# A change to a kernel

A Trainium2 kernel in Tile for eight cores. Each change is traced through the code before it is run; then its result is given, and at the end why.

## The inputs

From the reference program:

~~~python
D_MODEL = 2048
BATCH = 1
SEQ = 256
DEPTH = 1
PLE_DIM = 256
SC_WIDTH = D_MODEL // 2
SC_KERNEL = 3
CF_WIDTH = D_MODEL // 2
CF_KERNEL = 31
GLA_HEADS = 4
GLA_KEY_DIM = D_MODEL // 2
GLA_VAL_DIM = D_MODEL
GLA_DK = GLA_KEY_DIM // GLA_HEADS
GLA_DV = GLA_VAL_DIM // GLA_HEADS
GLA_GATE_RANK = 16
GLA_GATE_NORMALIZER = 16.0
GLA_CHUNK = 64
D_FF = -(-8 * D_MODEL // (3 * 256)) * 256
EPS = 1e-6
IN_SPLITS = (SC_WIDTH, SC_WIDTH, SC_WIDTH,
             CF_WIDTH, CF_WIDTH,
             GLA_KEY_DIM, GLA_KEY_DIM, GLA_VAL_DIM,
             GLA_VAL_DIM, GLA_GATE_RANK,
             D_MODEL, D_MODEL, D_MODEL)
IN_COLS = sum(IN_SPLITS)
kernel_name = "hybrid_conv_conformer_gla_trunk"
_drawn_inputs = setup_float32
def setup_float32(seed: int = 0) -> dict:
    key = jax.random.key(0)
    ks = jax.random.split(key, 24)
    nrm = lambda k, shape, scale: jax.random.normal(k, shape, jnp.float32) * scale
    gain = lambda k, shape: 1.0 + 0.05 * jax.random.normal(k, shape, jnp.float32)
    L = DEPTH
    return {
        "x": nrm(ks[0], (BATCH, SEQ, D_MODEL), 1.0),
        "p": nrm(ks[1], (DEPTH, BATCH, SEQ, PLE_DIM), 1.0),
        "g_mix": gain(ks[2], (L, D_MODEL)),
        "w_in": nrm(ks[3], (L, D_MODEL, IN_COLS), D_MODEL ** -0.5),
        "sc_conv_w": nrm(ks[4], (L, SC_KERNEL, SC_WIDTH), SC_KERNEL ** -0.5),
        "sc_conv_b": nrm(ks[5], (L, SC_WIDTH), 0.01),
        "w_sc_out": nrm(ks[6], (L, SC_WIDTH, D_MODEL), SC_WIDTH ** -0.5),
        "cf_conv_w": nrm(ks[7], (L, CF_KERNEL, CF_WIDTH), CF_KERNEL ** -0.5),
        "cf_conv_b": nrm(ks[8], (L, CF_WIDTH), 0.01),
        "cf_ln_g": gain(ks[9], (L, CF_WIDTH)),
        "cf_ln_b": nrm(ks[10], (L, CF_WIDTH), 0.01),
        "w_cf_out": nrm(ks[11], (L, CF_WIDTH, D_MODEL), CF_WIDTH ** -0.5),
        "w_gla_gk": nrm(ks[12], (L, GLA_GATE_RANK, GLA_KEY_DIM), GLA_GATE_RANK ** -0.5),
        "b_gla_gk": nrm(ks[13], (L, GLA_KEY_DIM), 0.01),
        "g_gla_norm": gain(ks[14], (L, GLA_DV)),
        "w_gla_out": nrm(ks[15], (L, GLA_VAL_DIM, D_MODEL), GLA_VAL_DIM ** -0.5),
        "w_o": nrm(ks[16], (L, D_MODEL, D_MODEL), D_MODEL ** -0.5),
        "g_ffn": gain(ks[17], (L, D_MODEL)),
        "w_gate_up": nrm(ks[18], (L, D_MODEL, 2 * D_FF), D_MODEL ** -0.5),
        "w_down": nrm(ks[19], (L, D_FF, D_MODEL), D_FF ** -0.5),
        "g_ple": gain(ks[20], (L, D_MODEL)),
        "w_ple_gate": nrm(ks[21], (L, D_MODEL, D_MODEL), D_MODEL ** -0.5),
        "w_ple": nrm(ks[22], (L, PLE_DIM, D_MODEL), PLE_DIM ** -0.5),
        "g_final": gain(ks[23], (D_MODEL,)),
    }
def setup_float32(seed=0):
    import zlib
    import numpy as np
    out = dict(_drawn_inputs(seed))
    spreads = {}
    factors = {'sc_conv_b': 21.535,
     'cf_conv_b': 8.0,
     'cf_ln_g': 3.468,
     'cf_ln_b': 33.236,
     'b_gla_gk': 8.0,
     'g_gla_norm': 4.379,
     'g_ple': 30.682,
     'g_ffn': 3.052}
    for name, (base, spread) in spreads.items():
        noise = np.random.default_rng([zlib.crc32(name.encode()), seed]).standard_normal(out[name].shape)
        drawn = base * np.exp(spread * noise) if base else spread * noise
        out[name] = __import__('jax').numpy.asarray(drawn.astype(out[name].dtype))
    for name, factor in factors.items():
        out[name] = (out[name] * factor).astype(out[name].dtype)
    return out
def setup_inputs():
    return {k: jnp.asarray(v).astype(jnp.bfloat16) for k, v in setup_float32(0).items()}
~~~

## The kernel

This version passes the check below. Parts that the changes do not touch are left out, as marked.

~~~python
import numpy as np
import concourse.bass as bass
from concourse import mybir
G8 = [list(range(8))]
BF = mybir.dt.bfloat16
F32 = mybir.dt.float32
ACT = mybir.ActivationFunctionType
ALU = mybir.AluOpType
AX = mybir.AxisListType
CORES = ("core_a", "core_b", "hbm")
PAIRS = ("core_a", "core_b")
D = 2048
T = 256
P = 128
KT = D // P
EPS = 1e-6
O_SCB, O_SCC, O_SCX, O_CFA, O_CFG = 0, 1024, 2048, 3072, 4096
O_Q, O_K, O_V, O_G, O_LR = 5120, 6144, 7168, 9216, 11264
O_MA, O_MB, O_MC = 11280, 13328, 15376
SUB = 32
RD = float(D) ** -0.5
NB = T // SUB
# ... lines 23 to 44 left out
ET = mybir.EngineType
ORDER = {ET.PE, ET.DVE, ET.Activation, ET.SP}
def kernel(tc, ins, outs):
    nc = tc.nc
    out = outs[0]
    V, S, PE, GP = nc.vector, nc.scalar, nc.tensor, nc.gpsimd
# ... lines 51 to 54 left out
    with ExitStack() as st:
# ... lines 56 to 59 left out
        pt = st.enter_context(tc.psum_pool(name="pt", bufs=2))
        est = ExitStack()
        ep = est.enter_context(tc.sbuf_pool(name="early", bufs=1))
        tpool = [est.enter_context(tc.sbuf_pool(name="tmpe", bufs=8))]
        nbuf = [4, 2]
        class _TP:
            def tile(self, shape, dt, name, bufs=None):
                n_ = int(np.prod(shape[1:])) * (4 if dt == F32 else 2)
                if bufs == 1:
                    return ep.tile(shape, dt, name=name)
                tag, nb = ("f16", 8) if n_ <= 16 else ("f512", nbuf[0]) if n_ <= 512 else ("f1k", nbuf[1])
                return tpool[0].tile(shape, dt, name=name, tag=tag, bufs=nb)
        tp = _TP()
        def win_slice(off, width, k0=0, k1=KT):
            return w_in[0, k0 * P:k1 * P, bass.ds(off, width)].rearrange("(k p) c -> p k c", p=P)
        def wload(dst, src):
            nc.sync.dma_start(out=dst, in_=src)
# ... lines 77 to 80 left out
        identb = cst.tile([P, P], BF, name="identb")
        rows1 = cst.tile([KT, P], BF, name="rows1")
        wgk = cst.tile([17, 256], BF, name="wgk")
        mask0 = cst.tile([P, 2 * P], BF, name="mask0")
        ident32 = cst.tile([P, P], F32, name="ident32")
        ones32 = cst.tile([P, P], F32, name="ones32")
        xe = ap_.tile([P, 4 * D], BF, name="xe")
# ... lines 88 to 97 left out
        onesb = cst.tile([P, P], BF, name="onesb")
        V.memset(onesb[:], 1.0)
        NBK = 4
        SB = T // NBK
        KW = NBK * T
        mhalf = cst.tile([P, 4], F32, name="mhalf")
        V.memset(mhalf[:], -0.5)
        Kp = ep.tile([P, 2, KW + T], BF, name="Kp")
        V.memset(Kp[:], 0.0)
        rows = cst.tile([64, P], BF, name="rows")
        R_ = {}
# ... lines 109 to 119 left out
        NR = n
        BIG = 12288
        def big(nm):
            return wp.tile([P, BIG], BF, name=nm, tag="big", bufs=5)
        def part(t, off, k, w):
            return t[:, off:off + k * w].rearrange("p (k c) -> p k c", c=w)
        bg0, bg1, bg2, bg3 = big("bg0"), big("bg1"), big("bg2"), big("bg3")
        wlr = cst.tile([P, KT, 16], BF, name="wlr")
# ... lines 128 to 133 left out
        def load_win(dst, off):
            for k0 in (0, 8):
                wload(dst[:, k0:k0 + 8, :], win_slice(off, dst.shape[2], k0, k0 + 8))
# ... lines 137 to 140 left out
        x_own = ep.tile([P, 2, 256], BF, name="x_own")
        p_sb = cst.tile([P, 2, 256], BF, name="p_sb")
        gfin = cst.tile([P, 256], BF, name="gfin")
        w_ple = cst.tile([P, 2, 256], BF, name="w_ple")
        def load_k16(t, src):
            for k0 in (0, 8):
                wload(t[:, k0:k0 + 8, :], src[0, k0 * P:(k0 + 8) * P, :].rearrange("(k p) c -> p k c", p=P))
        def gate(dst, src):
            V.tensor_copy(dst, src)
        bg4 = big("bg4")
        wo, wpg = part(bg4, 0, KT, 256), part(bg4, 4096, KT, 256)
        HV = [(0, P), (P, T)]
        def vc(nm, i=0):
            return vec[:, R_[nm] + i:R_[nm] + i + 1]
        def rsqrt(dst, ms):
            return GP.tensor_tensor(dst, ms, mhalf[:, 0:ms.shape[1]], ALU.pow)
        def allgather(dst, src, pat, stream):
            with tc.collective(replica_groups=G8, shared_outs=[dst], sems=1, stream=stream) as cc:
                inc = cc.remote_dma_broadcast_einops(dst, src, remote_sem=cc.sems[0], repeat=pat)
                cc.wait_inc(cc.sems[0], inc, acquire=[dst])
        ms_ctx = tc.manual_schedule(engines=ORDER)
        ms_ctx.__enter__()
        wps = pt.tile([P, P], F32, name="wps", tag="s0", bufs=1)
        for _ in range(56):
            PE.matmul(wps[:], lhsT=onesb[:], rhs=onesb[:], start=True, stop=True)
        gmix = cst.tile([P, KT], F32, name="gmix")
        hT = ep.tile([P, KT, T], BF, name="hT")
        ss = cst.tile([P, 2, 5], F32, name="ss")
        V.memset(ss[:, :, 4:5], EPS)
        r0 = cst.tile([P, 2], F32, name="r0")
        dgr = ep.tile([P, 2, P], BF, name="dgr")
        CK = 31
        gbuf = ap_.tile([P, 2, 2112], BF, name="gbuf")
        gflat = gbuf[:].rearrange("p a b -> p (a b)")
        dgw = gflat[:, 0:CK * P].rearrange("p (k c) -> p k c", c=P)
        rsm = tp.tile([P, 2], F32, name="rsm", bufs=1)
        HD = D // 2
        gm_ps = pt.tile([P, KT], BF, name="gm_ps", tag="t")
        PE.transpose(gm_ps[:], rows1[:], identb[:KT, :KT])
        def sq(h, q_):
            o = q_ * HD
            V.scalar_tensor_tensor(gflat[:, 0:HD // 2], x_sb[:, h, o:o + HD // 2], 1.0 / D, x_sb[:, h, o:o + HD // 2],
                                   ALU.mult, ALU.mult, accum_out=ss[:, h, q_ * 2:q_ * 2 + 1])
            S.activation(gflat[:, HD:HD + HD // 2], x_sb[:, h, o + HD // 2:o + HD], ACT.Square, scale=RD,
                         accum_out=ss[:, h, q_ * 2 + 1:q_ * 2 + 2])
        def rsum(h):
            V.tensor_reduce(rsm[:, h:h + 1], ss[:, h, :], AX.X, ALU.add)
            return rsqrt(r0[:, h:h + 1], rsm[:, h:h + 1])
        def diag(h):
            V.tensor_scalar(dgr[:, h, :], identb[:], r0[:, h:h + 1], None, ALU.mult)
        def trg(h, k0):
            tr = ps.tile([P, 4, P], F32, name="tr", tag="m")
            for j in range(4):
                PE.matmul(tr[:, j, :], lhsT=x_sb[:, h, (k0 + j) * P:(k0 + j + 1) * P], rhs=dgr[:, h, :],
                          start=True, stop=True)
            return tr
        def trv(h, k0, tr):
            if k0 % 8 == 0 or (h == 1 and k0 == 12):
                V.tensor_tensor(hT[:, k0:k0 + 4, h * P:(h + 1) * P], tr[:],
                                gmix[:, k0:k0 + 4].unsqueeze(2).to_broadcast([P, 4, P]), ALU.mult)
            else:
                for j in range(4):
                    S.activation(hT[:, k0 + j, h * P:(h + 1) * P], tr[:, j, :], ACT.Copy,
                                 scale=gmix[:, k0 + j:k0 + j + 1])
# ... lines 205 to 207 left out
        rsum(0)
        sq(1, 0)
        diag(0)
        trs = [trg(0, k0) for k0 in range(0, KT, 4)]
        sq(1, 1)
        pw_i = rsum(1)
        trv(0, 0, trs[0])
# ... lines 215 to 219 left out
        v_ps = pt.tile([P, 64], BF, name="v_ps", tag="t")
        PE.transpose(v_ps[:, :NR], rows[:NR, :], identb[:NR, :NR])
        vec = cst.tile([P, 64], F32, name="vec")
# ... lines 223 to 225 left out
        with tc.issue_after(getattr(pw_i, "ins", pw_i)):
            nc.gpsimd.dma_start(out=mask0[:], in_=ctab[:])
        def colmm(dst, w, c0):
            for k in range(KT):
                PE.matmul(dst, lhsT=w[:, k, c0:c0 + P], rhs=hT[:, k, :], start=(k == 0), stop=(k == KT - 1))
        def colmm2(w):
            z = ps.tile([P, 2, T], F32, name="zp", tag="m")
            for t_ in range(2):
                colmm(z[:, t_, :], w, t_ * P)
            return z
        V.tensor_copy(ident32[:], identb[:])
        lrT = cst.tile([17, T], BF, name="lrT")
        V.memset(lrT[:], 1.0)
        lp = ps.tile([16, T], F32, name="lp", tag="m")
        qkp = ps.tile([P, T], F32, name="qkp", tag="m")
        for a, b in HV:
            for k in range(KT):
                PE.matmul(lp[:, a:b], lhsT=wlr[:, k, :], rhs=hT[:, k, a:b], start=(k == 0), stop=(k == KT - 1))
            for k in range(KT):
                PE.matmul(qkp[:, a:b], lhsT=wqk[:, k, 0:P], rhs=hT[:, k, a:b], start=(k == 0), stop=(k == KT - 1))
        S.copy(lrT[0:16, :], lp[:])
        qkq = ps.tile([P, T], F32, name="qkq", tag="m")
        gp = pt.tile([P, 2, T], F32, name="gp", tag="t")
# ... lines 249 to 253 left out
        qkm = ep.tile([P, 2 * T], BF, name="qkm")
        S.copy(qkm[:, 0:T], qkp[:])
        S.copy(qkm[:, T:2 * T], qkq[:])
        rq = xe[:, 4096:8192].rearrange("p (r f) -> p r f", r=8)
        allgather(rq, qkm[:], "R p f -> S p R f", "qk")
        kz = ep.tile([P, 2, T], BF, name="kz")
# ... lines 260 to 264 left out
        load_win(wma, pid * 256 + O_MA)
        F2 = [P, 2, T]
        ab = ep.tile(F2, F32, name="ab")
        mn = ep.tile(F2, F32, name="mn")
        V.tensor_scalar(mn[:], gp[:], 0.0, None, ALU.min)
        V.scalar_tensor_tensor(ab[:], mn[:], 2.0, gp[:], ALU.mult, ALU.subtract)
        S.preload_act_table_set("natural_log_exp_and_others")
        S.activation(ab[:], ab[:], ACT.Exp)
        S.activation(ab[:], ab[:], ACT.Ln, bias=1.0)
        S.preload_act_table_set("exp_and_others")
        V.tensor_tensor(mn[:], mn[:], ab[:], ALU.subtract)
        zer = ep.tile([P, T], F32, name="zer")
        GP.memset(zer[:], 0.0)
        bcum = ep.tile(F2, F32, name="bcum")
        for t_ in range(2):
            V.tensor_tensor_scan(bcum[:, t_, :], mn[:, t_, :], zer[:], 0.0, ALU.add, ALU.add)
        b4 = bcum[:].rearrange("p t (b s) -> p (t b) s", s=SB)
        ctr = b4[:, :, SB // 2 - 1:SB // 2]
        dd = ep.tile([P, 2 * NBK, SB], F32, name="dd")
        V.tensor_tensor(dd[:], b4, ctr.to_broadcast([P, 2 * NBK, SB]), ALU.subtract)
        V.tensor_scalar(dd[:], dd[:], 960.0, -960.0, ALU.min, ALU.max)
        bc16 = cst.tile([P, 2 * NBK], F32, name="bc16")
        V.tensor_scalar(bc16[:], ctr.rearrange("p a o -> p (a o)"), 1.0 / 16, None, ALU.mult)
        for c0 in range(0, CK, 4):
            c1 = min(CK, c0 + 4)
            GP.tensor_tensor(dgw[:, c0:c1, :], identb[:].unsqueeze(1).to_broadcast([P, c1 - c0, P]),
                             vec[:, R_["cf_w"] + c0:R_["cf_w"] + c1].unsqueeze(2).to_broadcast([P, c1 - c0, P]), ALU.mult)
        vb = ep.tile([P, 2, 256], BF, name="vb")
        vp = ps.tile([P, 2, 256], F32, name="vp", tag="m")
        for h in range(2):
            for k in range(KT):
                PE.matmul(vp[:, h, :], lhsT=hT[:, k, h * P:(h + 1) * P], rhs=wv[:, k, :], start=(k == 0), stop=(k == KT - 1))
        S.copy(vb[:], vp[:])
        cgp = ps.tile([P, T], F32, name="cgp", tag="m")
        colmm(cgp[:], wcg, 0)
        csig = zer
        S.activation(csig[:], cgp[:], ACT.Tanh, scale=0.5)
        u_pad = ep.tile([P, CK - 1 + T], BF, name="u_pad")
        V.memset(u_pad[:, 0:CK - 1], 0.0)
        en = ep.tile([P, 2, NBK, SB], BF, name="en")
        S.activation(en[:].rearrange("p t b s -> p (t b s)"), dd[:].rearrange("p b s -> p (b s)"), ACT.Exp, scale=-1.0 / 16)
        eq = ep.tile(F2, BF, name="eq")
        S.activation(eq[:].rearrange("p t s -> p (t s)"), dd[:].rearrange("p b s -> p (b s)"), ACT.Exp, scale=1.0 / 16)
        V.tensor_copy(kz[:].rearrange("p t s -> p (t s)").unsqueeze(1), rq[:, bass.ds(head * 2 + 1, 1), :])
        Qp = ep.tile(F2, BF, name="Qp")
# ... lines 310 to 313 left out
        eb = ep.tile([P, 2, NBK, T], BF, name="eb")
        for B in range(1, NBK):
            w_ = B * SB
            for t_ in range(2):
                S.activation(eb[:, t_, B, :w_], bcum[:, t_, :w_], ACT.Exp, scale=-1.0 / 16,
                             bias=bc16[:, t_ * NBK + B:t_ * NBK + B + 1])
            V.tensor_tensor(Kp[:, :, B * T:B * T + w_], kz[:, :, :w_], eb[:, :, B, :w_], ALU.mult)
        V.tensor_scalar(csig[:], csig[:], 0.5, 0.5, ALU.mult, ALU.add)
        cap = ps.tile([P, T], F32, name="cap", tag="m")
        colmm(cap[:], wca, 0)
        V.tensor_tensor(u_pad[:, CK - 1:], cap[:], csig[:], ALU.mult)
        P0 = ep.tile([P, T], BF, name="P0")
        P1 = ep.tile([P, P], BF, name="P1")
        s0 = pt.tile([P, T], F32, name="s0", tag="s0", bufs=1)
        s1 = pt.tile([P, P], F32, name="s1", tag="s1", bufs=1)
# ... lines 329 to 332 left out
        HB = NBK // 2
        for B in range(HB, NBK):
            for t_ in range(2):
                PE.matmul(s1[:, (B - HB) * SB:(B - HB + 1) * SB], lhsT=Kp[:, t_, B * T + P:B * T + 2 * P],
                          rhs=Qp[:, t_, B * SB:(B + 1) * SB], start=(t_ == 0), stop=(t_ == 1))
        V.scalar_tensor_tensor(P0[:], s0[:], 1e30, mask0[:], ALU.min, ALU.mult)
        V.scalar_tensor_tensor(P1[:], s1[:], 1e30, mask0[:, 0:P], ALU.min, ALU.mult)
        sccp = ps.tile([P, T], F32, name="sccp", tag="m")
        colmm(sccp[:], wscc, 0)
        scc = tp.tile([P, T], F32, name="scc", bufs=1)
        S.copy(scc[:], sccp[:])
        oT = mn
        st6 = cst.tile([P, 6], F32, name="st6")
        sqo = ep.tile(F2, BF, name="sqo")
        op_ = ps.tile(F2, F32, name="op_", tag="m")
        for e in range(2):
            PE.matmul(op_[:, e, :], lhsT=vb[:, 0, e * P:(e + 1) * P], rhs=P0[:], start=True, stop=False)
            PE.matmul(op_[:, e, P:T], lhsT=vb[:, 1, e * P:(e + 1) * P], rhs=P1[:], start=False, stop=True)
        V.tensor_copy(oT[:], op_[:])
        S.activation(sqo[:].rearrange("p e t -> p (e t)"), op_[:].rearrange("p e t -> p (e t)"), ACT.Square)
        cv = ps.tile([P, T], F32, name="cv", tag="m")
        for j in range(CK):
            PE.matmul(cv[:], lhsT=dgw[:, j, :], rhs=u_pad[:, j:j + T], start=(j == 0), stop=(j == CK - 1))
        sp = pt.tile([P, 6], F32, name="sp", tag="t")
        for h in range(2):
            for e in range(2):
                PE.matmul(sp[:, 4 + h:5 + h], lhsT=sqo[:, e, h * P:(h + 1) * P], rhs=onesb[:, 0:1], start=(e == 0), stop=(e == 1))
        cacc = ep.tile([P, T], F32, name="cacc")
        cb = ep.tile(F2, BF, name="cb")
        V.tensor_scalar(cb[:, 0, :], cv[:], vc("cf_b"), None, ALU.add)
        S.activation(cb[:, 1, :], cv[:], ACT.Square, bias=vc("cf_b"))
        V.tensor_scalar(cacc[:], cv[:], vc("cf_b"), None, ALU.add)
        scxp = ps.tile([P, T], F32, name="scxp", tag="m")
        for k in range(KT):
            PE.matmul(scxp[:], lhsT=wscx[:, k, :], rhs=hT[:, k, :], start=(k == 0), stop=(k == KT - 1))
            if k == 7:
                for h in range(2):
                    for q_ in range(2):
                        PE.matmul(sp[:, q_ * 2 + h:q_ * 2 + h + 1], lhsT=cb[:, q_, h * P:(h + 1) * P], rhs=onesb[:, 0:1], start=True, stop=True)
                V.tensor_copy(st6[:], sp[:])
        stg = ap_.tile([P, 8, 6], F32, name="stg")
        allgather(stg[:], st6[:], "R p f -> S p R f", "st")
# ... lines 375 to 381 left out
        s_pad = ep.tile([P, 2 + T], F32, name="s_pad")
        V.memset(s_pad[:, 0:2], 0.0)
        V.tensor_tensor(s_pad[:, 2:], scc[:], scxp[:], ALU.mult)
        sacc = tp.tile([P, T], F32, name="sacc", bufs=1)
        V.tensor_scalar(sacc[:], s_pad[:, 0:T], vc("sc_w", 0), vc("sc_b"), ALU.mult, ALU.add)
        for j in range(1, 3):
            V.scalar_tensor_tensor(sacc[:], s_pad[:, j:j + T], vc("sc_w", j), sacc[:], ALU.mult, ALU.add)
        bps = ps.tile([P, T], F32, name="bps", tag="m")
        colmm(bps[:], wscb, 0)
        msg1 = [ap_.tile([P, 4, P], BF, name=f"msg1_{h}") for h in range(2)]
# ... lines 392 to 394 left out
        cs4 = cst.tile([P, 4], F32, name="cs4")
        V.tensor_reduce(cs4[:], stg[:, :, 0:4].rearrange("p r f -> p f r"), AX.X, ALU.add)
        mr = cst.tile([P, 6], F32, name="mr")
        mu = mr[:, 0:2]
        V.tensor_scalar(mu, cs4[:, 0:2], 1.0 / 1024, None, ALU.mult)
        mu2 = cst.tile([P, 2], F32, name="mu2")
        V.tensor_tensor(mu2[:], mu, mu, ALU.mult)
        var = cst.tile([P, 4], F32, name="var")
        V.scalar_tensor_tensor(var[:, 0:2], cs4[:, 2:4], 1.0 / 1024, mu2[:], ALU.mult, ALU.subtract)
        go2 = cst.tile([P, 2], F32, name="go2")
        V.tensor_reduce(go2[:], stg[:, bass.ds(head * 2, 2), 4:6].rearrange("p r f -> p f r"), AX.X, ALU.add)
        V.tensor_scalar(var[:, 2:4], go2[:], 1.0 / 512, None, ALU.mult)
        V.tensor_scalar(var[:], var[:], EPS, None, ALU.add)
        rsqrt(mr[:, 2:6], var[:])
        hl = tp.tile([P, 8], BF, name="hl")
# ... lines 410 to 415 left out
        th = ab
        S.activation(th[:].rearrange("p e t -> p (e t)"), gz[:].rearrange("p e t -> p (e t)"), ACT.Tanh, scale=0.5)
        V.tensor_scalar(th[:], th[:], 0.5, 0.5, ALU.mult, ALU.add)
        for e in range(2):
            V.scalar_tensor_tensor(th[:, e, :], gz[:, e, :], vc("gn", e), th[:, e, :], ALU.mult, ALU.mult)
        V.tensor_tensor(oT[:], oT[:], th[:], ALU.mult)
        sm = ap_.tile([P, 3, 2, T], BF, name="sm")
        def mgate(i, mz=None, cols=slice(0, T)):
            if mz is None:
                mz = colmm2(wm[i])
            mt = tp.tile(F2, BF, name="mt")
            S.activation(mt[:].rearrange("p e t -> p (e t)"), mz[:].rearrange("p e t -> p (e t)"), ACT.Tanh, scale=0.5)
            V.tensor_scalar(sm[:, i, :, :], mt[:], 0.5, 0.5, ALU.mult, ALU.add)
        mz0 = ps.tile(F2, F32, name="mz0", tag="m")
        colmm(mz0[:, 0, :], wm[0], 0)
        dgf = dg.rearrange("p n c -> p (n c)")
        B1 = pt.tile([P, 4 * P], F32, name="B1", tag="t")
        B2 = pt.tile([P, 2 * P], F32, name="B2", tag="t")
        PE.matmul(B1[:], lhsT=onesb[:], rhs=dgf[:, 0:4 * P], start=True, stop=False)
        PE.matmul(B1[:, 0:2 * P], lhsT=onesb[:], rhs=dgf[:, 6 * P:8 * P], start=False, stop=True)
        PE.matmul(B2[:], lhsT=onesb[:], rhs=dgf[:, 4 * P:6 * P], start=True, stop=True)
        colmm(mz0[:, 1, :], wm[0], P)
        for h, (a, b) in enumerate(HV):
            V.tensor_tensor(cacc[:, a:b], cacc[:, a:b], B1[:, a:b], ALU.subtract)
            V.tensor_tensor(cacc[:, a:b], cacc[:, a:b], B1[:, T + a:T + b], ALU.mult)
            V.tensor_scalar(cacc[:, a:b], cacc[:, a:b], vc("ln_g"), vc("ln_b"), ALU.mult, ALU.add)
            ct = tp.tile([P, P], F32, name="ct")
            S.activation(ct[:], cacc[:, a:b], ACT.Tanh, scale=0.5)
            V.tensor_tensor(msg1[h][:, 2:4, :], oT[:, :, a:b], B2[:, a:b].unsqueeze(1).to_broadcast([P, 2, P]), ALU.mult)
            V.tensor_scalar(ct[:], ct[:], 0.5, 0.5, ALU.mult, ALU.add)
# ... lines 446 to 461 left out
        bgg, bgu = big("bgg"), big("bgu")
        wgu = [part(bgg, 0, KT, 704), part(bgu, 0, KT, 704)]
        pid704 = pid * 704
        FC = 256
        def load_gu(j, i, k0, k1):
            c0, c1 = ((0, FC), (FC, 704))[j]
            wload(wgu[i][:, k0:k1, c0:c1],
                  w_gu[0, k0 * P:k1 * P, bass.ds(pid704 + i * 5632 + c0, c1 - c0)].rearrange("(k p) c -> p k c", p=P))
        load_gu(0, 0, 0, 8)
        load_gu(0, 0, 8, 16)
# ... lines 472 to 475 left out
        xoT = cst.tile([P, 2, T], F32, name="xoT")
        pT = cst.tile([P, 2, T], BF, name="pT")
        def tr4(src, dst):
            xp = pt.tile([P, 2, T], BF, name="xp", tag="t")
            for c in range(2):
                for h in range(2):
                    PE.transpose(xp[:, c, h * P:(h + 1) * P], src[:, h, c * P:(c + 1) * P], identb[:])
            S.copy(dst[:], xp[:])
        tr4(x_own, xoT)
        def mhalf_gate(h):
            a, b = HV[h]
            mz = ps.tile([P, 2, P], F32, name="mzh", tag="m")
            for c in range(2):
                for k in range(KT):
                    PE.matmul(mz[:, c, :], lhsT=wmc[:, k, c * P:(c + 1) * P], rhs=hT[:, k, a:b], start=(k == 0), stop=(k == KT - 1))
            mt = tp.tile([P, 2, P], BF, name="mth")
            S.activation(mt[:], mz[:], ACT.Tanh, scale=0.5)
            V.tensor_scalar(sm[:, 2, :, a:b], mt[:], 0.5, 0.5, ALU.mult, ALU.add)
        mhalf_gate(0)
        g2 = []
        for h, (a, b) in enumerate(HV):
            ev = y1[h]
            msg2 = ap_.tile([P, 2, P], BF, name=f"msg2_{h}")
            ups = [ps.tile([P, 3, P], F32, name="up", tag="m") for c in range(2)]
# ... lines 500 to 504 left out
            for c in range(2):
                cs = slice(c * P, (c + 1) * P)
                for r in range(8):
                    for e in range(2):
                        PE.matmul(ups[c][:, 2, :], lhsT=wgla[:, r * 2 + e, cs], rhs=ev[:, r, 2 + e, :],
                                  start=(r == 0 and e == 0), stop=(r == 7 and e == 1))
            ts = []
            for c in range(2):
                t1 = tp.tile([P, P], F32, name="t1")
                t2 = tp.tile([P, P], F32, name="t2")
                V.tensor_tensor(t1[:], ups[c][:, 0, :], sm[:, 0, c, a:b], ALU.mult)
                V.tensor_tensor(t2[:], ups[c][:, 1, :], sm[:, 1, c, a:b], ALU.mult)
                V.tensor_tensor(t1[:], t1[:], t2[:], ALU.add)
                ts.append(t1)
            for c in range(2):
                t3 = tp.tile([P, P], F32, name="t3")
                V.tensor_tensor(t3[:], ups[c][:, 2, :], sm[:, 2, c, a:b], ALU.mult)
                V.tensor_tensor(msg2[:, c, :], ts[c][:], t3[:], ALU.add)
            ev2 = gbuf[:, h, 0:2048].rearrange("p (r f) -> p r f", r=8)
            allgather(ev2, msg2[:].rearrange("p s t -> p (s t)"), "R p f -> S p R f", f"b{h}")
            g2.append(ev2)
            if h == 0:
                gate(wgu[1][0:1, 0, 0:1], msg2[0:1, 1, 0:1])
                load_gu(0, 1, 0, 8)
                load_gu(0, 1, 8, 16)
# ... lines 530 to 533 left out
        tpool[0] = st.enter_context(tc.sbuf_pool(name="tmpl", bufs=8, reuse_waits="tile"))
        x1 = lp_.tile([P, 2, T], F32, name="x1")
        class Send:
            def __init__(self, xv, gname, h, stream):
                self.xv, self.gname, self.h, self.stream = xv, gname, h, stream
                self.msg = lp_.tile([P, 2, P], BF, name=f"msg{stream}_{h}")
                self.sq = lp_.tile([P, 2, P], BF, name=f"sq{stream}_{h}")
                self.st = lp_.tile([P, 1], F32, name=f"st{stream}_{h}")
                self.st8 = lp_.tile([P, 9], F32, name=f"st8{stream}_{h}")
                V.memset(self.st8[:, 8:9], EPS)
            def put(self, c):
                a, b = HV[self.h]
                V.tensor_scalar(self.msg[:, c, :], self.xv[:, c, a:b], vc(self.gname, c), None, ALU.mult)
                S.activation(self.sq[:, c, :], self.xv[:, c, a:b], ACT.Square, scale=RD)
            def go(self, dst):
                allgather(dst, self.msg[:].rearrange("p c t -> p (c t)"), "R p f -> S p R f", f"{self.stream}{self.h}")
                return dst
            def stat(self):
                sp = pt.tile([P, 1], F32, name="sp", tag="t")
                for c in range(2):
                    PE.matmul(sp[:], lhsT=self.sq[:, c, :], rhs=onesb[:, 0:1], start=(c == 0), stop=(c == 1))
                V.tensor_copy(self.st[:], sp[:])
                allgather(self.st8[:, 0:8].unsqueeze(2), self.st[:], "R p f -> S p R f", f"s{self.stream}{self.h}")
            def rs(self):
                s8 = tp.tile([P, 1], F32, name="s8")
                V.tensor_reduce(s8[:], self.st8[:], AX.X, ALU.add)
                r = tp.tile([P, 1], F32, name="rr")
                rsqrt(r[:], s8[:])
                return r
        def g4buf(nm):
            return lp_.tile([P, 8, 262], BF, name=nm, tag="g4", bufs=2)[:, :, 0:256]
        def gslot(i):
            return gbuf[:, i, 0:2048].rearrange("p (r f) -> p r f", r=8)
        g3 = []
        cs_ = []
        g3d = [g4buf("ev3_0"), g4buf("ev3_1")]
        prev = None
        for h, (a, b) in enumerate(HV):
            snd = Send(x1, "g_ffn", h, "c")
            for c in range(2):
                xp_ = ps.tile([P, P], F32, name="xp_", tag="m")
                for k in range(KT):
                    PE.matmul(xp_[:], lhsT=wo[:, k, c * P:(c + 1) * P], rhs=g2[h][:, k // 2, (k % 2) * P:(k % 2 + 1) * P],
                              start=(k == 0), stop=(k == KT - 1))
                V.tensor_tensor(x1[:, c, a:b], xp_[:], xoT[:, c, a:b], ALU.add)
                snd.put(c)
            g3.append(snd.go(g3d[h]))
            cs_.append(snd)
            if h == 0:
                tr4(p_sb, pT)
                pw = lp_.tile([P, 2, 256], BF, name="pw")
                for h in range(2):
                    pp = pt.tile([P, 256], F32, name="pp", tag="t")
                    for c in range(2):
                        PE.matmul(pp[:], lhsT=pT[:, c, h * P:(h + 1) * P], rhs=w_ple[:, c, :], start=(c == 0), stop=(c == 1))
                    S.mul(pw[:, h, :], pp[:], 0.5)
                snd.stat()
                gate(wgu[0][0:1, 0, FC:FC + 1], snd.st[0:1, 0:1])
                load_gu(1, 0, 0, 4)
                load_gu(1, 0, 4, 8)
        wrem = lp_.tile([P, KT, P], BF, name="wrem")
        R1s = [lp_.tile([P, P], F32, name=f"R1_{h}") for h in range(2)]
        def ffn_r(h):
            r1 = cs_[h].rs()
            dg = tp.tile([P, P], F32, name="dg")
            V.tensor_scalar(dg[:], ident32[:], r1[:], None, ALU.mult)
            return dg
        def ffn_b(h, dg):
            bp = pt.tile([P, P], F32, name="bp", tag="t")
            PE.matmul(bp[:], lhsT=ones32[:], rhs=dg[:], start=True, stop=True)
            S.copy(R1s[h][:], bp[:])
        dgs = {}
        def ffmm(fp, h, w, cs):
            evb = g3[h]
            for k in range(KT):
                PE.matmul(fp, lhsT=w[:, k, cs], rhs=evb[:, k // 2, (k % 2) * P:(k % 2 + 1) * P],
                          start=(k == 0), stop=(k == KT - 1))
        msg4s = [[lp_.tile([P, 2 + 2 * j, P], BF, name=f"msg4_{h}{j}") for j in range(2)] for h in range(2)]
        ev4s = [xe[:, 0:6144], lp_.tile([P, 6144], BF, name="ev4_1")[:]]
        for h in range(2):
            V.memset(msg4s[h][1][64:128, 3, :], 0.0)
        def ffn_half(h, j):
            msg4, R1 = msg4s[h][j], R1s[h]
            ev4 = ev4s[h][:, j * 2048:2048 + j * 4096].rearrange("p (r s t) -> p r s t", r=8, s=2 + 2 * j)
            def evac(i, gsrc, usrc, np_):
                g_ = tp.tile([P, P], F32, name="g_")
                V.tensor_tensor(g_[:np_, :], gsrc, R1[:np_, :], ALU.mult)
                s_ = tp.tile([P, P], F32, name="s_")
                S.activation(s_[:np_, :], g_[:np_, :], ACT.Silu)
                u_ = tp.tile([P, P], F32, name="u_")
                if np_ == P:
                    V.tensor_tensor(u_[:], usrc, R1[:], ALU.mult)
                else:
                    S.copy(u_[0:64, :], usrc)
                    V.tensor_tensor(u_[0:64, :], u_[0:64, :], R1[0:64, :], ALU.mult)
                V.tensor_tensor(msg4[:np_, i, :], s_[:np_, :], u_[:np_, :], ALU.mult)
            def ug(i):
                FU = ps.tile([P, P], F32, name="FU", tag="m")
                ffmm(FU[:], h, wgu[1], slice((2 * j + i) * P, (2 * j + i + 1) * P))
                evac(i, FG[:, i, :], FU[:], P)
            FG = ps.tile([P, 3, P], F32, name="FG", tag="m")
            for i in range(2 + j):
                ffmm(FG[:, i, :], h, wgu[0], slice((2 * j + i) * P, (2 * j + i + 1) * P))
                if j == 0 and i == 0:
                    if h == 0:
                        cs_[1].stat()
                        gate(wgu[0][0:1, 8, FC:FC + 1], cs_[1].st[0:1, 0:1])
                        load_gu(1, 0, 8, 12)
                        load_gu(1, 0, 12, 16)
                        for k0 in range(0, KT, 4):
                            load_gu(1, 1, k0, k0 + 4)
                    dgs[h] = ffn_r(h)
            if j == 0:
                ffn_b(h, dgs[h])
            ug(0)
            ug(1)
            if j == 1:
                if h == 0:
                    S.copy(wrem[:, :, 0:64], wgu[0][:, :, 640:704])
                    V.tensor_copy(wrem[:, :, 64:128], wgu[1][:, :, 640:704])
                FR = ps.tile([P, P], F32, name="FR", tag="m")
                ffmm(FR[:], h, wrem, slice(0, P))
                evac(3, FR[0:64, :], FR[64:128, :], 64)
                ug(2)
            allgather(ev4.rearrange("p r s t -> p r (s t)"), msg4[:].rearrange("p s t -> p (s t)"),
                      "R p f -> S p R f", f"d{h}{j}")
            g4[h].append(ev4)
# ... lines 661 to 664 left out
        def load_dn(b_):
            n_ = 128 if b_ < 5 else 64
            wload(wdn[0:n_, b_ * 8:b_ * 8 + 8, :], wdv[b_ * P:b_ * P + n_, :, :])
        ffn_half(0, 0)
        gate(wdn[0:1, 0, 0:1], msg4s[0][0][0:1, 1, 0:1])
# ... lines 670 to 672 left out
        gate(wdn[0:1, 16, 0:1], msg4s[1][0][0:1, 1, 0:1])
        for b_ in range(2, 6):
            load_dn(b_)
        ffn_half(0, 1)
        gate(wpg[0:1, 0, 0:1], msg4s[0][1][0:1, 2, 0:1])
        load_k16(wpg, ins["w_ple_gate"])
        ffn_half(1, 1)
        x2 = lp_.tile([P, 2, T], F32, name="x2")
        x2s = [lp_.tile([P, 256], F32, name=f"x2s_{h}") for h in range(2)]
        def x2tr(h):
            x2t = ps.tile([P, 256], F32, name="x2t", tag="m")
            for c in range(2):
                PE.transpose(x2t[:, c * P:(c + 1) * P], x2[:, c, HV[h][0]:HV[h][1]], ident32[:])
            S.copy(x2s[h][:], x2t[:])
            V.tensor_tensor(x2s[h][:], x2s[h][:], pw[:, h, :], ALU.add)
        g5 = []
        es_ = []
        prev = None
        for h, (a, b) in enumerate(HV):
            snd = Send(x2, "g_ple", h, "e")
            dps = [ps.tile([P, P], F32, name="dp_", tag="m") for c in range(2)]
            for j in range(2):
                for c in range(2):
                    cs = slice(c * P, (c + 1) * P)
                    for i in range(2 + 2 * j):
                        b_ = 2 * j + i
                        for r in range(8):
                            if b_ == 5:
                                PE.matmul(dps[c][:], lhsT=wdn[0:64, 40 + r, cs], rhs=g4[h][1][0:64, r, 3, :], start=False, stop=(r == 7))
                            else:
                                PE.matmul(dps[c][:], lhsT=wdn[:, b_ * 8 + r, cs], rhs=g4[h][j][:, r, i, :],
                                          start=(b_ == 0 and r == 0), stop=False)
                        if j == 0 and i == 1 and c == 0 and prev is not None:
                            prev.stat()
                            x2tr(0)
                    if j == 1:
                        V.tensor_tensor(x2[:, c, a:b], dps[c][:], x1[:, c, a:b], ALU.add)
                        snd.put(c)
            g5.append(snd.go(gslot(h)))
            es_.append(snd)
            prev = snd
        def plemm(h, gp_, c0, c1):
            for k in range(KT):
                PE.matmul(gp_, lhsT=g5[h][:, k // 2, (k % 2) * P:(k % 2 + 1) * P], rhs=wpg[:, k, c0:c1],
                          start=(k == 0), stop=(k == KT - 1))
                if h == 0 and k == 10:
                    es_[1].stat()
                    x2tr(1)
        m6 = [lp_.tile([P, 131], F32, name=f"msg6_{h}") for h in range(2)]
        ev6s = [lp_.tile([P, 8, 131], F32, name=f"ev6_{h}", tag="g4", bufs=2) for h in range(2)]
        def ple_fin(h, gp_, rh, c0, c1, j):
            n_ = c1 - c0
            th = tp.tile([P, n_], BF, name="thp")
            S.activation(th[:], gp_, ACT.Tanh, scale=rh[:])
            t = tp.tile([P, n_], BF, name="thw")
            V.tensor_tensor(t[:], th[:], pw[:, h, c0:c1], ALU.mult)
            x3 = tp.tile([P, n_], F32, name="x3")
            V.tensor_tensor(x3[:], t[:], x2s[h][:, c0:c1], ALU.add)
            sqx = tp.tile([P, n_], BF, name="sqx")
            S.activation(sqx[:], x3[:], ACT.Square, scale=RD, accum_out=m6[h][:, 128 + j:129 + j])
            V.tensor_tensor(m6[h][:].bitcast(BF)[:, c0:c1], x3[:], gfin[:, c0:c1], ALU.mult)
        def rhalf(h):
            r2 = es_[h].rs()
            rh = tp.tile([P, 1], F32, name="rh")
            V.tensor_scalar(rh[:], r2[:], 0.5, None, ALU.mult)
            return rh
        def finish(h):
            a, b = HV[h]
            ev6 = ev6s[h]
            s8 = tp.tile([P, 1], F32, name="s8f")
            V.tensor_reduce(s8[:], ev6[:, :, 128:131], AX.XY, ALU.add)
            r3 = tp.tile([P, 1], F32, name="r3")
            rsqrt(r3[:], s8[:])
            eb6 = ev6[:].rearrange("p r f -> p (r f)").bitcast(BF).rearrange("p (r f) -> p r f", r=8)
            ob = xe[:, 6144 * (1 - h):6144 * (1 - h) + 2048].rearrange("p (r f) -> p r f", r=8)
            for j0, j1 in ((0, 3), (3, 6)):
                V.tensor_scalar(ob[:, j0:j1, :], eb6[:, j0:j1, 0:256], r3[:], None, ALU.mult)
            S.activation(ob[:, 6:8, :], eb6[:, 6:8, 0:256], ACT.Copy, scale=r3[:])
            for j0, j1, q_ in ((0, 3, nc.sync), (3, 6, nc.sync), (6, 8, nc.scalar)):
                q_.dma_start(out=out[0, a:b, j0 * 256:j1 * 256], in_=ob[:, j0:j1, :].rearrange("p r f -> p (r f)"))
        def send6(h):
            allgather(ev6s[h][:], m6[h][:], "R p f -> S p R f", f"f{h}")
        V.memset(m6[0][:, 129:130], 0.0)
        for h in range(2):
            V.memset(m6[h][:, 130:131], EPS / 8)
        rh0 = rhalf(0)
        gp0 = ps.tile([P, 256], F32, name="gp0", tag="m")
        plemm(0, gp0[:], 0, 256)
        ple_fin(0, gp0[:], rh0, 0, 256, 0)
        send6(0)
        rh1 = rhalf(1)
        for j in range(2):
            gp1 = ps.tile([P, P], F32, name="gp1", tag="m")
            plemm(1, gp1[:], j * P, (j + 1) * P)
            ple_fin(1, gp1[:], rh1, j * P, (j + 1) * P, j)
        send6(1)
        finish(0)
# ... lines 770 to 772 left out
~~~

## The check

Each version is built for the chip and then run in the instruction-level simulator with its race detector on. The run must end, and the outputs must be finite and agree with the reference within bounds. A version can fail by a data race, a semaphore race, a deadlock, NaN or inf, wrong values, a read of memory that it has not written, or a refusal by the build. The simulator fills memory that was never written with NaN and refuses most reads of bytes that still belong to an earlier tile. Tile gives a tile its slot at its first write; tiles of one tag take their slots in the order in which the code first writes them, while other ready work may be reordered; a deadlock over slots is found when the kernel is built.

## Change 1, to the kernel above

~~~diff
--- before.py
+++ after.py
@@ -285,8 +285,9 @@
         V.tensor_scalar(dd[:], dd[:], 960.0, -960.0, ALU.min, ALU.max)
         bc16 = cst.tile([P, 2 * NBK], F32, name="bc16")
         V.tensor_scalar(bc16[:], ctr.rearrange("p a o -> p (a o)"), 1.0 / 16, None, ALU.mult)
-        for c0 in range(0, CK, 4):
-            c1 = min(CK, c0 + 4)
+        PT = 19
+        for c0 in range(0, PT, 4):
+            c1 = min(PT, c0 + 4)
             GP.tensor_tensor(dgw[:, c0:c1, :], identb[:].unsqueeze(1).to_broadcast([P, c1 - c0, P]),
                              vec[:, R_["cf_w"] + c0:R_["cf_w"] + c1].unsqueeze(2).to_broadcast([P, c1 - c0, P]), ALU.mult)
         vb = ep.tile([P, 2, 256], BF, name="vb")
@@ -322,6 +323,20 @@
         cap = ps.tile([P, T], F32, name="cap", tag="m")
         colmm(cap[:], wca, 0)
         V.tensor_tensor(u_pad[:, CK - 1:], cap[:], csig[:], ALU.mult)
+        va = [ep.tile([P, T], F32, name=f"va{i}") for i in range(2)]
+        vtaps = list(range(PT, CK))
+        def vtap(n_):
+            for _ in range(n_):
+                if not vtaps:
+                    return
+                j = vtaps.pop(0)
+                a_ = va[(j - PT) % 2]
+                if j - PT == 0:
+                    V.tensor_scalar(a_[:], u_pad[:, j:j + T], vc("cf_w", j), vc("cf_b"), ALU.mult, ALU.add)
+                elif j - PT == 1:
+                    V.tensor_scalar(a_[:], u_pad[:, j:j + T], vc("cf_w", j), None, ALU.mult)
+                else:
+                    V.scalar_tensor_tensor(a_[:], u_pad[:, j:j + T], vc("cf_w", j), a_[:], ALU.mult, ALU.add)
         P0 = ep.tile([P, T], BF, name="P0")
         P1 = ep.tile([P, P], BF, name="P1")
         s0 = pt.tile([P, T], F32, name="s0", tag="s0", bufs=1)
@@ -337,6 +352,7 @@
                           rhs=Qp[:, t_, B * SB:(B + 1) * SB], start=(t_ == 0), stop=(t_ == 1))
         V.scalar_tensor_tensor(P0[:], s0[:], 1e30, mask0[:], ALU.min, ALU.mult)
         V.scalar_tensor_tensor(P1[:], s1[:], 1e30, mask0[:, 0:P], ALU.min, ALU.mult)
+        vtap(6)
         sccp = ps.tile([P, T], F32, name="sccp", tag="m")
         colmm(sccp[:], wscc, 0)
         scc = tp.tile([P, T], F32, name="scc", bufs=1)
@@ -348,20 +364,31 @@
         for e in range(2):
             PE.matmul(op_[:, e, :], lhsT=vb[:, 0, e * P:(e + 1) * P], rhs=P0[:], start=True, stop=False)
             PE.matmul(op_[:, e, P:T], lhsT=vb[:, 1, e * P:(e + 1) * P], rhs=P1[:], start=False, stop=True)
-        V.tensor_copy(oT[:], op_[:])
+        S.copy(oT[:], op_[:])
+        vtap(12)
+        V.tensor_tensor(va[0][:], va[0][:], va[1][:], ALU.add)
         S.activation(sqo[:].rearrange("p e t -> p (e t)"), op_[:].rearrange("p e t -> p (e t)"), ACT.Square)
         cv = ps.tile([P, T], F32, name="cv", tag="m")
-        for j in range(CK):
-            PE.matmul(cv[:], lhsT=dgw[:, j, :], rhs=u_pad[:, j:j + T], start=(j == 0), stop=(j == CK - 1))
+        for j in range(PT):
+            PE.matmul(cv[:], lhsT=dgw[:, j, :], rhs=u_pad[:, j:j + T], start=(j == 0), stop=(j == PT - 1))
         sp = pt.tile([P, 6], F32, name="sp", tag="t")
         for h in range(2):
             for e in range(2):
                 PE.matmul(sp[:, 4 + h:5 + h], lhsT=sqo[:, e, h * P:(h + 1) * P], rhs=onesb[:, 0:1], start=(e == 0), stop=(e == 1))
         cacc = ep.tile([P, T], F32, name="cacc")
         cb = ep.tile(F2, BF, name="cb")
+        V.tensor_tensor(cacc[:], cv[:], va[0][:], ALU.add)
+        S.copy(cb[:, 0, :], cacc[:])
+        V.tensor_tensor(cb[:, 1, :], cacc[:], cacc[:], ALU.mult)
+        sp = pt.tile([P, 6], F32, name="sp", tag="t")
+        for h in range(2):
+            for e in range(2):
+                PE.matmul(sp[:, 4 + h:5 + h], lhsT=sqo[:, e, h * P:(h + 1) * P], rhs=onesb[:, 0:1], start=(e == 0), stop=(e == 1))
+        cacc = ep.tile([P, T], F32, name="cacc")
+        cacc = ep.tile([P, T], F32, name="cacc")
+        cb = ep.tile(F2, BF, name="cb")
         V.tensor_scalar(cb[:, 0, :], cv[:], vc("cf_b"), None, ALU.add)
         S.activation(cb[:, 1, :], cv[:], ACT.Square, bias=vc("cf_b"))
-        V.tensor_scalar(cacc[:], cv[:], vc("cf_b"), None, ALU.add)
         scxp = ps.tile([P, T], F32, name="scxp", tag="m")
         for k in range(KT):
             PE.matmul(scxp[:], lhsT=wscx[:, k, :], rhs=hT[:, k, :], start=(k == 0), stop=(k == KT - 1))
@@ -534,17 +561,18 @@
         tpool[0] = st.enter_context(tc.sbuf_pool(name="tmpl", bufs=8, reuse_waits="tile"))
         x1 = lp_.tile([P, 2, T], F32, name="x1")
         class Send:
-            def __init__(self, xv, gname, h, stream):
+            def __init__(self, xv, gname, h, stream, half=1.0):
+                self.half = half
                 self.xv, self.gname, self.h, self.stream = xv, gname, h, stream
                 self.msg = lp_.tile([P, 2, P], BF, name=f"msg{stream}_{h}")
                 self.sq = lp_.tile([P, 2, P], BF, name=f"sq{stream}_{h}")
                 self.st = lp_.tile([P, 1], F32, name=f"st{stream}_{h}")
                 self.st8 = lp_.tile([P, 9], F32, name=f"st8{stream}_{h}")
-                V.memset(self.st8[:, 8:9], EPS)
+                V.memset(self.st8[:, 8:9], EPS / half ** 2)
             def put(self, c):
                 a, b = HV[self.h]
                 V.tensor_scalar(self.msg[:, c, :], self.xv[:, c, a:b], vc(self.gname, c), None, ALU.mult)
-                S.activation(self.sq[:, c, :], self.xv[:, c, a:b], ACT.Square, scale=RD)
+                S.activation(self.sq[:, c, :], self.xv[:, c, a:b], ACT.Square, scale=RD / self.half)
             def go(self, dst):
                 allgather(dst, self.msg[:].rearrange("p c t -> p (c t)"), "R p f -> S p R f", f"{self.stream}{self.h}")
                 return dst
@@ -602,7 +630,7 @@
             bp = pt.tile([P, P], F32, name="bp", tag="t")
             PE.matmul(bp[:], lhsT=ones32[:], rhs=dg[:], start=True, stop=True)
             S.copy(R1s[h][:], bp[:])
-        dgs = {}
+        dgs = {0: ffn_r(0)}
         def ffmm(fp, h, w, cs):
             evb = g3[h]
             for k in range(KT):
@@ -642,15 +670,15 @@
                         load_gu(1, 0, 12, 16)
                         for k0 in range(0, KT, 4):
                             load_gu(1, 1, k0, k0 + 4)
-                    dgs[h] = ffn_r(h)
             if j == 0:
                 ffn_b(h, dgs[h])
             ug(0)
+            if j == 0 and h == 0:
+                dgs[1] = ffn_r(1)
+            if j == 1 and h == 0:
+                V.tensor_copy(wrem[:, :, 64:128], wgu[1][:, :, 640:704])
             ug(1)
             if j == 1:
-                if h == 0:
-                    S.copy(wrem[:, :, 0:64], wgu[0][:, :, 640:704])
-                    V.tensor_copy(wrem[:, :, 64:128], wgu[1][:, :, 640:704])
                 FR = ps.tile([P, P], F32, name="FR", tag="m")
                 ffmm(FR[:], h, wrem, slice(0, P))
                 evac(3, FR[0:64, :], FR[64:128, :], 64)
@@ -673,6 +701,7 @@
         gate(wdn[0:1, 16, 0:1], msg4s[1][0][0:1, 1, 0:1])
         for b_ in range(2, 6):
             load_dn(b_)
+        S.copy(wrem[:, :, 0:64], wgu[0][:, :, 640:704])
         ffn_half(0, 1)
         gate(wpg[0:1, 0, 0:1], msg4s[0][1][0:1, 2, 0:1])
         load_k16(wpg, ins["w_ple_gate"])
@@ -689,7 +718,7 @@
         es_ = []
         prev = None
         for h, (a, b) in enumerate(HV):
-            snd = Send(x2, "g_ple", h, "e")
+            snd = Send(x2, "g_ple", h, "e", 0.5)
             dps = [ps.tile([P, P], F32, name="dp_", tag="m") for c in range(2)]
             for j in range(2):
                 for c in range(2):
@@ -715,12 +744,12 @@
             for k in range(KT):
                 PE.matmul(gp_, lhsT=g5[h][:, k // 2, (k % 2) * P:(k % 2 + 1) * P], rhs=wpg[:, k, c0:c1],
                           start=(k == 0), stop=(k == KT - 1))
-                if h == 0 and k == 10:
+                if h == 0 and k == 6:
                     es_[1].stat()
                     x2tr(1)
         m6 = [lp_.tile([P, 131], F32, name=f"msg6_{h}") for h in range(2)]
         ev6s = [lp_.tile([P, 8, 131], F32, name=f"ev6_{h}", tag="g4", bufs=2) for h in range(2)]
-        def ple_fin(h, gp_, rh, c0, c1, j):
+        def ple_fin(h, gp_, rh, c0, c1, j, mid=lambda: None):
             n_ = c1 - c0
             th = tp.tile([P, n_], BF, name="thp")
             S.activation(th[:], gp_, ACT.Tanh, scale=rh[:])
@@ -728,14 +757,11 @@
             V.tensor_tensor(t[:], th[:], pw[:, h, c0:c1], ALU.mult)
             x3 = tp.tile([P, n_], F32, name="x3")
             V.tensor_tensor(x3[:], t[:], x2s[h][:, c0:c1], ALU.add)
+            ret = mid()
             sqx = tp.tile([P, n_], BF, name="sqx")
             S.activation(sqx[:], x3[:], ACT.Square, scale=RD, accum_out=m6[h][:, 128 + j:129 + j])
             V.tensor_tensor(m6[h][:].bitcast(BF)[:, c0:c1], x3[:], gfin[:, c0:c1], ALU.mult)
-        def rhalf(h):
-            r2 = es_[h].rs()
-            rh = tp.tile([P, 1], F32, name="rh")
-            V.tensor_scalar(rh[:], r2[:], 0.5, None, ALU.mult)
-            return rh
+            return ret
         def finish(h):
             a, b = HV[h]
             ev6 = ev6s[h]
@@ -745,22 +771,21 @@
             rsqrt(r3[:], s8[:])
             eb6 = ev6[:].rearrange("p r f -> p (r f)").bitcast(BF).rearrange("p (r f) -> p r f", r=8)
             ob = xe[:, 6144 * (1 - h):6144 * (1 - h) + 2048].rearrange("p (r f) -> p r f", r=8)
-            for j0, j1 in ((0, 3), (3, 6)):
+            for j0, j1 in ((0, 3), (3, 5)):
                 V.tensor_scalar(ob[:, j0:j1, :], eb6[:, j0:j1, 0:256], r3[:], None, ALU.mult)
-            S.activation(ob[:, 6:8, :], eb6[:, 6:8, 0:256], ACT.Copy, scale=r3[:])
-            for j0, j1, q_ in ((0, 3, nc.sync), (3, 6, nc.sync), (6, 8, nc.scalar)):
+            S.activation(ob[:, 5:8, :], eb6[:, 5:8, 0:256], ACT.Copy, scale=r3[:])
+            for j0, j1, q_ in ((0, 3, nc.sync), (3, 5, nc.sync), (5, 8, nc.scalar)):
                 q_.dma_start(out=out[0, a:b, j0 * 256:j1 * 256], in_=ob[:, j0:j1, :].rearrange("p r f -> p (r f)"))
         def send6(h):
             allgather(ev6s[h][:], m6[h][:], "R p f -> S p R f", f"f{h}")
         V.memset(m6[0][:, 129:130], 0.0)
         for h in range(2):
             V.memset(m6[h][:, 130:131], EPS / 8)
-        rh0 = rhalf(0)
+        rh0 = es_[0].rs()
         gp0 = ps.tile([P, 256], F32, name="gp0", tag="m")
         plemm(0, gp0[:], 0, 256)
-        ple_fin(0, gp0[:], rh0, 0, 256, 0)
+        rh1 = ple_fin(0, gp0[:], rh0, 0, 256, 0, lambda: es_[1].rs())
         send6(0)
-        rh1 = rhalf(1)
         for j in range(2):
             gp1 = ps.tile([P, P], F32, name="gp1", tag="m")
             plemm(1, gp1[:], j * P, (j + 1) * P)
~~~

### Trace

1. Hunks in order.
 - Diagonal weights: `dgw` is built for `PT = 19` taps instead of 31.
 - `va` (two f32 `[P, T]` tiles in `ep`) and `vtap` are added: Vector multiply-adds over `u_pad`, `vec` and `va`.
 - `vtap(6)` follows the `P1` product.
 - The `oT` copy moves to the Scalar engine. `vtap(12)` and the sum of `va` are added. The `cv` loop is cut to 19 taps. New writes of `cacc` and `cb` appear, then a second `sp`, two further `cacc` tiles and a second `cb`. The old write of `cacc` is removed.
 - `Send` takes `half`.
 - `ffn_r` moves earlier, and the `wrem` copies move.
 - The tail changes: `k == 6`, `mid`, `rhalf` removed, and a 3/2/3 output split in `finish`.

2. Diagonals. `for c0 in range(0, PT, 4)` gives 0..4, 4..8, 8..12, 12..16, 16..19, so columns 0 to 18 of `dgw` are written. The reader is `for j in range(PT): PE.matmul(cv[:], lhsT=dgw[:, j, :]`, with j = 0 to 18. Nothing unwritten is read there. The stop flag falls at j = 18, which ends the group.

3. Vector taps. `vtaps` is 19 to 30, twelve entries. `vtap(6)` takes 19 to 24 and `vtap(12)` takes 25 to 30 and then returns on the empty list. j = 19 writes `va[0]` with weight and bias; j = 20 writes `va[1]` with weight alone; j = 21 accumulates into `va[0]`; j = 30 is index 11 and accumulates into `va[1]`. Both tiles are written before any read. The slice `u_pad[:, 30:286]` fits the width 30 + 256 = 286. Each scalar operand is a `[P, 1]` f32 column of `vec`, and all operands lie in SBUF. The sum `va[0] + va[1]` follows j = 30 on the Vector queue, and Tile generates the semaphores for it.

4. `S.copy(oT[:], op_[:])`: Scalar reads PSUM and writes f32 SBUF. The `Square` on the same engine also reads `op_`. `oT` is `mn`, last read by the scan on Vector, an access that Tile tracks. This hunk is sound.

5. The conv block. Printed after the change, in order:
 - `cacc = ep.tile([P, T], F32, name="cacc")` (call it c1) and `cb` (b1);
 - `V.tensor_tensor(cacc[:], cv[:], va[0][:], ALU.add)` writes c1, with one PSUM input;
 - `S.copy(cb[:, 0, :], cacc[:])` and the Vector square write b1;
 - a second `sp` of tag "t", with its four matmuls into columns 4 and 5;
 - `cacc = ep.tile(...)` (c2), `cacc = ep.tile(...)` (c3), and `cb = ep.tile(...)` (b2);
 - `V.tensor_scalar(cb[:, 0, :], cv[:], vc("cf_b"), ...)` and `S.activation(cb[:, 1, :], cv[:], ...)` write b2.

 Question: does anything write c3 before its first read? The old line `V.tensor_scalar(cacc[:], cv[:], vc("cf_b"), None, ALU.add)` is deleted by this hunk, and the name `cacc` now points at c3. The next printed use is `V.tensor_tensor(cacc[:, a:b], cacc[:, a:b], B1[:, a:b], ALU.subtract)` in the `HV` loop. For h = 0 it reads c3 columns 0 to 127 before any printed write; its own output is the first write.

6. Could the left-out lines write it? Between the conv block and that loop lie the hidden lines 375 to 381, 392 to 394 and 410 to 415 of the original numbering. The earlier kernel filled `cacc` wholly by the deleted line, and the diff touches none of the hidden parts, so a hidden full fill would have been redundant there. The printed lines show no writer.

7. What the read meets. `ep` has `bufs=1`, and c1, c2 and c3 share one tag through their name. c2 is never written and takes no slot. c3 takes its slot at its first write, which is the in-place subtract itself; the bytes read there were last written under c1. The simulator refuses most reads of bytes belonging to an earlier tile. Had c3 a fresh place instead, the bytes would be never-written NaN. Either way the read is of memory not written under that tile.

8. Could a slot deadlock come before it? c1's accessors are the `cv` add, the copy into b1 and the square, all earlier in program order, so c3's wait on c1 is met. b2's first write waits for the copy and the square into b1, both earlier. For tag "t" with two slots, the first `sp` has only its matmuls as accessors; `gp` was last read by the Vector ops on `mn` and `ab`. The second `sp` gets a slot. There is no cycle.

9. The values would also be wrong: b2 takes `cv` plus bias with 19 of 31 taps, so the layer-norm statistics in `sp[:, q_ * 2 + h...]` describe a truncated conv. That ranks after step 7, since a refused read stops the run before any output.

10. `Send` with 0.5: the squares use `RD / 0.5`, four times the mean square, and the EPS column is EPS / 0.25 = 4 EPS. The power -0.5 gives half the old value, which equals `r2 * 0.5` of the removed `rhalf`. This agrees.

11. `dgs = {0: ffn_r(0)}` follows `snd.stat()` for h = 0 in the printed loop. `ffn_r(1)` comes after `cs_[1].stat()`, which sits in the i = 0 trip of `ffn_half(0, 0)`. The held `dg` for h = 1 is 128 f32, tag "f512". `ug(1)` then takes `g_`, `s_` and `u_`, three more, and `ffn_b(1, ...)` precedes the next `evac`. If `nbuf[0]` stays 4 this fits; lines that may change it are left out.

12. `wrem`: columns 0 to 63 are copied on Scalar after all `load_gu(1, 0, ...)` calls, and 64 to 127 on Vector after `ug(0)` of `ffn_half(0, 1)`. Both precede `ffmm(FR[:], h, wrem, ...)`.

13. Tail: `es_[1].stat()` at k = 6 precedes `es_[1].rs()` in `mid`. The `finish` split 0..3, 3..5, 5..8 covers all eight ranks with matching stores. `va` adds 2 KiB per partition to `ep`; the pool total cannot be formed from the printed lines.

14. Weighing: the read of the third `cacc` tile without a writer follows from program order and is certain on every schedule. It is met in the layer-norm loop, ahead of any wrong value at the output. The forecast is a failure by reading memory not written under that tile; a build-time refusal of the same read is the less likely form.

Verdict before the run: it reads memory that it has not written, or goes out of bounds (chance of passing: 2 in 100).

### Result

The version read memory that it had not written, or went out of bounds.

~~~text
concourse.bass_interp.WorkerFailure: Worker process crashed during simulation: 1 (exit code 1), 2 (exit code 1), 7 (exit code 1), 8 (exit code 1)
Worker 1 raised RuntimeError: Attempt to read data for sbuf tensor cacc_642 (id: 59) accessed memory that's potentially conflicting with
- cacc_631 (line 378, id: 57)
(The other workers' errors are in this exception's `raised`, and on stderr.)
~~~

## Trying a fix

Steps 5 and 7 found this: the reader `cacc_642` (id 59) is c3, and `cacc_631` (line 378, id 57) is c1. The repair deletes the repeated block, including the `cb` overwrite of step 9, so both names keep the tiles holding all 31 taps.

~~~diff
--- before.py
+++ after.py
@@ -381,13 +381,4 @@
         S.copy(cb[:, 0, :], cacc[:])
         V.tensor_tensor(cb[:, 1, :], cacc[:], cacc[:], ALU.mult)
-        sp = pt.tile([P, 6], F32, name="sp", tag="t")
-        for h in range(2):
-            for e in range(2):
-                PE.matmul(sp[:, 4 + h:5 + h], lhsT=sqo[:, e, h * P:(h + 1) * P], rhs=onesb[:, 0:1], start=(e == 0), stop=(e == 1))
-        cacc = ep.tile([P, T], F32, name="cacc")
-        cacc = ep.tile([P, T], F32, name="cacc")
-        cb = ep.tile(F2, BF, name="cb")
-        V.tensor_scalar(cb[:, 0, :], cv[:], vc("cf_b"), None, ALU.add)
-        S.activation(cb[:, 1, :], cv[:], ACT.Square, bias=vc("cf_b"))
         scxp = ps.tile([P, T], F32, name="scxp", tag="m")
         for k in range(KT):
~~~

The layer-norm loop now reads the `cacc` that the full-width add wrote, and `cb` carries the sum and square of 19 plus 12 taps with the bias once. The first `sp` supplies all six columns. No tile is added, and the failing version already built, so space holds. The remaining risk is a fault in the moved `ffn_r`, `wrem` or tail lines, which the early stop hid; steps 10 to 13 found none. Chance of passing: 90 in 100.

The patched version passed the check.

The run confirms that the fault is gone and that nothing behind it fails this check; the patched version was not run on a chip. The patch cures the fault. It gives up only the repeated block, and the split into 19 matrix taps and 12 Vector taps stays. Removing the `cb` refill was not tested alone, so the run does not prove that removal needed.

## Why change 1 failed

The rule comes from the check's own text: most reads of bytes that still belong to an earlier tile are refused, and this one was. Before the change the deleted full-width `V.tensor_scalar` write into `cacc` protected the in-place subtract.

The second fault has its own rule: layer-norm statistics have to be taken from the tensor that is normalized.

On a chip (not run) the subtract would probably find the first tile's correct bytes, but the layer-norm statistics, taken from the refilled `cb`, miss twelve taps, so the output would be wrong.

The trace in hindsight. The forecast was right. Step 5 decided it, and step 7 gave the mechanism; the message confirms its first alternative, the shared slot, over the NaN one. Step 6 rested on left-out lines, inferring that none fills `cacc`; the result settles that. Step 11 left the value of `nbuf[0]` open, and step 13 the size of the pool; the patched version keeps both places unchanged and passes, which settles them for this check. The second fault, named in step 9, never reached an output in the failing run, and the patched version removes its lines too.

To carry over. When a change moves a computation and leaves a repeated `tile()` call under the same Python name, check which tile the name holds at the next read and whether any line writes that tile first.
